# A change to a kernel

A Trainium2 kernel in Tile. Each change is traced through the code before it is run; then its result is given, and at the end why.

## The inputs

From the reference program:

~~~python
D_MODEL = 1024
BATCH = 1
SEQ = 512
DEPTH = 2
GRID_W = 64
CTX_LEN = 256
D_MIX = D_MODEL
CONV_W = D_MIX // 4
CONV_GROUPS = 4
CONV_K = 31
GLA_W = D_MIX // 4
GLA_HEADS = 4
GLA_DV = GLA_W // GLA_HEADS
GLA_DK = GLA_DV // 2
GLA_RANK = 16
GLA_GATE_NORM = 16.0
GLA_CHUNK = 64
ATT_W = D_MIX - CONV_W - GLA_W
HEAD_DIM = 64
N_HEADS = ATT_W // HEAD_DIM
N_KV_HEADS = 2
Q_BLOCK = 128
ROPE_BASE = 10000.0
ROT_FREQS = HEAD_DIM // 4
D_FF = 2816
N_MOD = 9
EPS = 1e-6
IN_SIZES = (CONV_W, CONV_W, GLA_HEADS * GLA_DK, GLA_HEADS * GLA_DK, GLA_W, GLA_W,
            GLA_RANK, GLA_RANK, ATT_W, N_KV_HEADS * HEAD_DIM, N_KV_HEADS * HEAD_DIM)
IN_WIDTH = sum(IN_SIZES)
kernel_name = "hymba_style_conv_gla_gqa_macaron_dit"
_drawn_inputs = setup_inputs
def setup_inputs(seed: int = 0) -> dict:
    key = jax.random.key(seed)
    ks = jax.random.split(key, 20)
    nrm = lambda k, shape, s: jax.random.normal(k, shape, jnp.float32) * s
    D = D_MODEL
    return {
        "x": nrm(ks[0], (BATCH, SEQ, D), 1.0),
        "c": nrm(ks[1], (BATCH, D), 1.0),
        "ctx": nrm(ks[2], (BATCH, CTX_LEN, D), 1.0),
        "c_ctx": nrm(ks[3], (D,), 1.0),
        "w_ada": nrm(ks[4], (DEPTH, D, N_MOD * D), 0.5 * D ** -0.5),
        "b_ada": nrm(ks[5], (DEPTH, N_MOD * D), 0.02),
        "g_norm": 1.0 + nrm(ks[6], (DEPTH, 3, D), 0.02),
        "w_ffn_in": nrm(ks[7], (DEPTH, 2, D, 2 * D_FF), D ** -0.5),
        "w_ffn_out": nrm(ks[8], (DEPTH, 2, D_FF, D), D_FF ** -0.5),
        "w_in": nrm(ks[9], (DEPTH, D, IN_WIDTH), D ** -0.5),
        "w_out": nrm(ks[10], (DEPTH, D_MIX, D), D_MIX ** -0.5),
        "w_dw": nrm(ks[11], (DEPTH, CONV_K, CONV_W), CONV_K ** -0.5),
        "b_dw": nrm(ks[12], (DEPTH, CONV_W), 0.02),
        "conv_norm_g": 1.0 + nrm(ks[13], (DEPTH, CONV_W), 0.02),
        "conv_norm_b": nrm(ks[14], (DEPTH, CONV_W), 0.02),
        "w_gla_gate": nrm(ks[15], (DEPTH, 2, GLA_RANK, GLA_HEADS * GLA_DK), GLA_RANK ** -0.5),
        "b_gla_gate": nrm(ks[16], (DEPTH, 2, GLA_HEADS * GLA_DK), 0.1),
        "gla_norm_g": 1.0 + nrm(ks[17], (DEPTH, GLA_HEADS, GLA_DV), 0.02),
        "q_norm_g": 1.0 + nrm(ks[18], (DEPTH, HEAD_DIM), 0.02),
        "k_norm_g": 1.0 + nrm(ks[19], (DEPTH, HEAD_DIM), 0.02),
    }
def setup_inputs(seed=0):
    import zlib
    import numpy as np
    out = dict(_drawn_inputs(seed))
    spreads = {}
    factors = {'ctx': 2.811,
     'g_norm': 6.318,
     'b_dw': 43.465,
     'conv_norm_g': 64.0,
     'conv_norm_b': 64.0,
     'b_gla_gate': 8.0,
     'gla_norm_g': 8.0,
     'q_norm_g': 8.0,
     'k_norm_g': 8.0}
    for name, (base, spread) in spreads.items():
        noise = np.random.default_rng([zlib.crc32(name.encode()), seed]).standard_normal(out[name].shape)
        drawn = base * np.exp(spread * noise) if base else spread * noise
        out[name] = __import__('jax').numpy.asarray(drawn.astype(out[name].dtype))
    for name, factor in factors.items():
        out[name] = (out[name] * factor).astype(out[name].dtype)
    return out
~~~

## The kernel

This version passes the check below. Parts that the changes do not touch are left out, as marked.

~~~python
import collections
import itertools
from contextlib import ExitStack
import concourse.bass as bass
import concourse.tile as tile
from concourse import mybir
from concourse._compat import with_exitstack
F32 = mybir.dt.float32
F32R = mybir.dt.float32r
I32 = mybir.dt.int32
AF = mybir.ActivationFunctionType
ALU = mybir.AluOpType
AX = mybir.AxisListType
PSUM = bass.MemoryType.PSUM
P = 128
D = 1024
KT = D // P
NX = 512
NCT = 256
T = NX + NCT
DEPTH = 2
FT = 22
N_MOD = 9
CONV_K = 31
EPS = 1e-6
TOKW = 416
O_BADA = 0
O_GN = 72
O_WDW = O_GN + 24
O_BDW = O_WDW + 62
O_CNG = O_BDW + 2
O_CNB = O_CNG + 2
O_GLG = O_CNB + 2
O_QN = O_GLG + 2
O_KN = O_QN + 1
CSTS = O_KN + 1
O_WG = CSTS
CSTW = O_WG + 256
G_ID = 0
G_CEN = 128
G_HM = 256
G_SEL = 260
G_UM = 262
G_ONE = 390
G_SEV = 391
GLBS = 394
G_UF = 394
G_UB = G_UF + 128
G_SF = G_UF + 256
G_SB = G_UF + 384
G_COS = G_UF + 512
G_SIN = G_COS + 512
GLBW = G_SIN + 512
SEGX = (0, NX)
SEGC = (NX, NCT)
SLOTS = {"a": 4, "b": 4, "c": 2, "d": 6, "A": 8, "E": 5, "F": 4, "v": 1, "q": 2, "m": 4}
HOLD = 2
ORDER = ['k001k1coos2oo2r', 'k101ock0o2323soro']
PD = [0, 1, 0, 1, 2, 2, 2, 2]
GN = [13, 16, 18, 19, 22, 24]
PC = [0, 1, 0, 1, 1, 1, 1, 0]
TAPS = 16
TP = 0
CP = 6
NS = [1, 4, 5]
APS = 0
FS = [2, 2]
FP = 1
FN = 2
FSTEP = 1
AM = 0
LA = 2
HEADS = 4
RAW = 4
RING = 5
DRAW = 2
DRING = 3
@with_exitstack
def backbone_kernel(ctx: ExitStack, tc: tile.TileContext, xT_d, cT_d, wada_d, w1_d, w2_d, wt_d, wk_d, wo_d,
                    cst_d, glb_d, out_d):
    nc = tc.nc
    const = ctx.enter_context(tc.tile_pool(name="const", bufs=1))
    wp = ctx.enter_context(tc.tile_pool(name="wp", bufs=1))
    sp = ctx.enter_context(tc.tile_pool(name="sp", bufs=1))
    sm = ctx.enter_context(tc.tile_pool(name="sm", bufs=4))
    big = ctx.enter_context(tc.tile_pool(name="big", bufs=2, space=PSUM))
    sml = ctx.enter_context(tc.tile_pool(name="sml", bufs=2, space=PSUM))
    park = ctx.enter_context(tc.tile_pool(name="park", bufs=1, space=bass.MemoryType.DRAM))
    glb = const.tile([P, GLBS], F32, name="glb")
    cst = [const.tile([P, CSTS], F32, name=f"cst{l}") for l in range(DEPTH)]
    mods = [const.tile([P, 2, N_MOD * KT], F32, name=f"mods{l}") for l in range(DEPTH)]
    gs = [const.tile([P, 2, 3 * KT], F32, name=f"gs{l}") for l in range(DEPTH)]
    spad = const.tile([P, 2 * KT + 30], F32, name="spad")
    sc = spad[:, :2 * KT].rearrange("p (k v) -> p k v", v=2)
# ... lines 95 to 97 left out
    sev = glb[:, G_SEV:G_SEV + 2]
# ... lines 99 to 101 left out
    def slot(tag, name, shape=(P, T), dt=F32):
        return sp.tile(list(shape), dt, tag=tag, name=name, bufs=SLOTS[tag[0]])
    def htiles(g, name, n=T):
        hh = [slot(("aaaacddd"[k]) + g, f"{name}h{k}", (P, n), F32R) for k in range(KT)]
        hl = [slot(("bbbbcddd"[k]) + g, f"{name}l{k}", (P, n), F32R) for k in range(KT)]
        return hh, hl
    def bigt(name):
        return big.tile([P, 1024], F32, tag="big", name=name)
    def smlt(name, shape=(P, 512), tag="sml"):
        return sml.tile(list(shape), F32, tag=tag, name=name, bufs=2 if tag == "sml" else 1)
    def load(src, n=1024):
        r = wp.tile([P, 1024], F32, tag="raw", name="raw", bufs=RAW)
        nc.sync.dma_start(out=r[:, :n], in_=src)
        return r
    def load_half(src):
        r = wp.tile([P, 512], F32, tag="rawd", name="rawd", bufs=DRAW)
        nc.sync.dma_start(out=r[:, :src.shape[1]], in_=src)
        return r
    def unit(src, tag="w"):
        n = src.shape[1]
        w = wp.tile([P, 2, 512], F32R, tag=tag, name=tag, bufs=RING if tag == "w" else DRING)
        split(w[:, 0, :n], w[:, 1, :n], src)
        return w[:, 0], w[:, 1]
    def load_split(src, n=512):
        r = load(src, 2 * n)
        u = [unit(r[:, i * n:(i + 1) * n], ("w", "wd")[i]) for i in range(2)]
        return lambda k: tuple(v[:, k % 4 * P:(k % 4 + 1) * P] for v in u[k // 4])
    def split(hi, lo, src):
        nc.scalar.copy(out=hi, in_=src)
        nc.vector.tensor_tensor(out=lo, in0=src, in1=hi.bitcast(F32), op=ALU.subtract)
    def rsqrt(v, n):
        y = sm.tile([P, 12], F32, tag="rsq_y", name="rsq_y")[:, :n]
        nv = sm.tile([P, 12], F32, tag="rsq_n", name="rsq_n")[:, :n]
        a = sm.tile([P, 12], F32, tag="rsq_a", name="rsq_a")[:, :n]
# ... lines 136 to 140 left out
        for _ in range(3):
# ... lines 142 to 144 left out
        return y
    def ada_out(l, m, ks, nv, src):
        n = len(ks)
        c = m * KT + ks[0]
        for v in range(nv):
            d = mods[l][:, v, c:c + n]
            nc.vector.tensor_tensor(out=d, in0=src(v), in1=cst[l][:, O_BADA + c:O_BADA + c + n], op=ALU.add)
            if m % 3 == 1:
                e = (m // 3) * KT + ks[0]
                nc.vector.scalar_tensor_tensor(out=gs[l][:, v, e:e + n], in0=d, scalar=1.0,
                                               in1=cst[l][:, O_GN + e:O_GN + e + n], op0=ALU.add, op1=ALU.mult)
            elif m in (2, 8):
                nc.vector.tensor_scalar(out=d, in0=d, scalar1=0.5, scalar2=None, op0=ALU.mult)
    def ada(l, todo):
        work = [(m, half, b) for m in todo for half in range(2) for b in range(2)]
        def fetch(m, half, b):
            rs = [slot("m", "adaw", (P, 512)) for _ in range(4)]
            for k, r in enumerate(rs):
                nc.sync.dma_start(out=r, in_=wada_d[l, m, 4 * b + k, :, half * 512:(half + 1) * 512])
            return rs
        nxt = fetch(*work[0])
        yield
        for i, (m, half, b) in enumerate(work):
            nv = 1 if l == DEPTH - 1 and m >= 5 else 2
            if b == 0:
                ps = smlt("adaps", tag="ao")
            for k, r in enumerate(nxt):
                nc.tensor.matmul(out=ps[32 * k:32 * k + 32, :], lhsT=spad[:, 2 * (4 * b + k):][:, :32], rhs=r, start=b == 0,
                                 stop=b == 1, skip_group_check=True, tile_position=(0, 32 * k))
            if i + 1 < len(work) and b == 0:
                nxt = fetch(*work[i + 1])
            if b == 1:
                a = slot("q", "adasb", (P, 512))
                nc.scalar.copy(out=a, in_=ps)
                if i + 1 < len(work):
                    nxt = fetch(*work[i + 1])
                yield
                ps = smlt("adapt", tag="ao")
                for s in range(4):
                    nc.tensor.matmul(out=ps[:, 2 * s:2 * s + 2], lhsT=a[:, s * P:(s + 1) * P], rhs=sev,
                                     start=True, stop=True, skip_group_check=True)
                ada_out(l, m, range(4 * half, 4 * half + 4), nv, lambda v: ps[:, v:8:2])
            yield
    def ada_first(l):
        cT = slot("c2", "cT", (P, KT, 2))
        nc.sync.dma_start(out=cT, in_=cT_d)
        nc.sync.dma_start(out=cst[l], in_=cst_d[l][:, :CSTS])
        nc.sync.dma_start(out=glb[:, :P], in_=glb_d[:, :P])
        nc.sync.dma_start(out=glb[:, G_ONE:], in_=glb_d[:, G_ONE:GLBS])
        nc.scalar.activation(out=sc, in_=cT, func=AF.Silu)
        nc.vector.memset(spad[:, 2 * KT:], 0.0)
        tags = itertools.cycle(["a2"] * 4 + ["b2"] * 4 + ["d2"] * 6 + ["a1"] * 4 + ["b1"] * 4 + ["d1"] * 6)
        for m in (1, 0):
            ps = smlt("adaps", tag=("ao", "pj")[m])
            for k in range(KT):
                for half in range(2):
                    r = slot(next(tags), "adaw", (P, 512))
                    nc.sync.dma_start(out=r, in_=wada_d[l, m, k, :, half * 512:(half + 1) * 512])
                    for s in range(4):
                        c = 2 * (4 * half + s)
                        nc.tensor.matmul(out=ps[:, c:c + 2], lhsT=r[:, s * P:(s + 1) * P], rhs=sc[:, k, :],
                                         start=(k == 0 and c == 0), stop=(k == KT - 1), skip_group_check=True)
            ada_out(l, m, range(KT), 2, lambda v: ps[:, v:2 * KT:2])
            yield
    def chain(*gens):
        for g in gens:
            yield from g
    def advance(gen, n=1):
        for _ in range(n):
            if next(gen, StopIteration) is StopIteration:
                return
    xt = [None] * KT
    class Stats:
        def __init__(self):
            self.acc = {}
            self.last = {}
            self.n = collections.Counter()
# ... lines 222 to 235 left out
        def spread(self, seg, st=None):
# ... lines 237 to 249 left out
            var = sm.tile([P, 4], F32, tag="var", name="var")
# ... lines 251 to 258 left out
    class Norm(Stats):
        def __init__(self, l, j, g):
            super().__init__()
            self.l, self.j, self.g = l, j, g
            self.hh = None
            self.pending = iter(())
        def feed(self, seg, k, j):
            done = self.square(seg, k)
            if seg == SEGX:
                advance(self.pending, PD[j])
            if done:
                advance(self.pending, KT)
                self.pending = self.finish(seg)
                if seg == SEGX:
                    advance(self.pending, KT + 2)
# ... lines 274 to 292 left out
    class Combos(Stats):
        TAGS = {"b": ["a2"] * 4 + ["b2"] * 4, "13": ["d2"] * 4 + ["c1"] * 2 + ["d1"] * 2, "24": ["a1"] * 4 + ["b1"] * 4,
                "22": ["d1"] * 4}
        def __init__(self, l, j, nh, room):
            super().__init__()
            self.l, self.j, self.nh, self.w = l, j, nh, nh + 2
            self.r = slot("v", "rinv", (P, 2, self.w))
            nc.gpsimd.memset(self.r[:, :, nh:], 1.0)
            self.factor = [self.factors(0)]
            self.x = {n: [None] * 4 for n in ("11", "21", "22", "T1", "T2", "T3", "T4")}
            self.b, self.room = {}, ("F", room)
            self.have = collections.Counter()
            self.steps = 0
            self.todo = []
        def half(self, h):
            return (h * self.nh, self.nh)
        def parts(self, h):
            a, b = h * self.nh, (h + 1) * self.nh
            return [(t, n, v) for t, n, v in ((a, min(b, NX) - a, 0), (max(a, NX), b - max(a, NX), 1)) if n > 0]
        def feed(self, h, k, j):
            if self.square(self.half(h), k) and h == 0:
                self.later(2, lambda: advance(self.factor[0]))
                self.later(5, lambda: advance(self.factor[0], 2))
            l, nh = self.l, self.nh
            i, p = divmod(k, 4)
            if (h, p) not in self.b:
                self.b[h, p] = slot(self.room[h], f"h{h}", (P, 2, self.w))
            a = self.b[h, p]
            for t, n, v in self.parts(h):
                o = t - h * nh
                nc.scalar.activation(out=a[:, i, o:o + n], in_=xt[k][:, t:t + n], func=AF.Copy,
                                     scale=gs[l][:, v, self.j * KT + k:self.j * KT + k + 1])
            c = 3 * self.j * KT + k
            nc.scalar.copy(out=a[:, i, nh:], in_=mods[l][:, v, c:c + 1].to_broadcast([P, 2]))
            self.have[h, p] += 1
            if self.have[h, p] == 2:
                self.combine(h, p)
            self.step()
        def later(self, n, act):
            self.todo.append((self.steps + n, act))
        def step(self):
            self.steps += 1
            due = [t for t in self.todo if t[0] < self.steps]
            self.todo = [t for t in self.todo if t[0] >= self.steps]
            for _, act in sorted(due, key=lambda t: t[0]):
                act()
        def factors(self, h, st=None):
            yield from self.spread(self.half(h), st)
            nc.scalar.copy(out=self.r[:, h, :self.nh], in_=self.rb[:, :self.nh])
            yield
        def pair(self, lag, name, src, tags, names, p):
            shape = (P, len(names), self.w)
            made = []
            def high():
                made.extend(slot(t, name + "hl"[i], shape, F32R) for i, t in enumerate(tags))
                nc.scalar.copy(out=made[0], in_=src)
                for e, n in enumerate(names):
                    self.x[n][p] = made[0][:, e], made[1][:, e]
            def low():
                nc.vector.tensor_tensor(out=made[1], in0=src, in1=made[0].bitcast(F32), op=ALU.subtract)
            self.later(lag, high)
            self.later(lag + 1, low)
        def combine(self, h, p):
            a = self.b[h, p]
            tags = {n: t[2 * p:2 * p + 2] for n, t in self.TAGS.items()}
            if h == 0:
                self.pair(0, "xb", a, tags["b"], ("11", "21"), p)
                return
            b = self.b[0, p]
            t = []
            def sums():
                t.append(slot("E", "t13", (P, 2, self.w)))
                nc.vector.tensor_tensor(out=t[0][:, 0], in0=a[:, 0], in1=b[:, 0], op=ALU.subtract)
                nc.gpsimd.tensor_tensor(out=b[:, 0], in0=a[:, 1], in1=t[0][:, 0], op=ALU.subtract)
                nc.vector.tensor_tensor(out=t[0][:, 1], in0=a[:, 1], in1=a[:, 0], op=ALU.subtract)
                nc.gpsimd.tensor_tensor(out=b[:, 1], in0=b[:, 1], in1=b[:, 0], op=ALU.subtract)
                self.pair(1, "xt", t[0], tags["13"], ("T1", "T3"), p)
            self.later(1, sums)
            self.single(2, a, p)
            self.pair(3, "xt", b, tags["24"], ("T2", "T4"), p)
        def single(self, lag, a, p):
            made = []
            def high():
                made.append(slot(self.TAGS["22"][p], "x22", (P, 2, self.w), F32R))
                nc.scalar.copy(out=made[0][:, 0], in_=a[:, 1])
                self.x["22"][p] = made[0][:, 0], made[0][:, 1]
            def low():
                nc.vector.tensor_tensor(out=made[0][:, 1], in0=a[:, 1], in1=made[0][:, 0].bitcast(F32),
                                        op=ALU.subtract)
            self.later(lag, high)
            self.later(lag + 1, low)
    def mm3(outs, w, m, segs, first, last):
        for o, (t0, n) in zip(outs, segs):
            nc.tensor.matmul(out=o, lhsT=w[0], rhs=m[0][:, t0:t0 + n], start=first, stop=False)
        for o, (t0, n) in zip(outs, segs):
            nc.tensor.matmul(out=o, lhsT=w[0], rhs=m[1][:, t0:t0 + n], start=False, stop=False)
        for o, (t0, n) in zip(outs, segs):
            nc.tensor.matmul(out=o, lhsT=w[1], rhs=m[0][:, t0:t0 + n], start=False, stop=last)
    def add_gated(l, mod, d, seg, o):
        t0, n = seg
        for a, b, v in ((t0, min(t0 + n, NX), 0), (max(t0, NX), t0 + n, 1)):
            if b > a:
                x = xt[d][:, a:b]
                nc.vector.scalar_tensor_tensor(out=x, in0=o[:, a - t0:b - t0],
                                               scalar=mods[l][:, v, mod * KT + d:mod * KT + d + 1],
                                               in1=x, op0=ALU.mult, op1=ALU.add)
# ... lines 399 to 403 left out
        def add(f, r):
            seq.append(("p", f, r))
            seq.extend(late)
            late.clear()
# ... lines 408 to 425 left out
    PLAN = plan()
    class Feed:
        def __init__(self, l, i):
            self.units = collections.deque()
            self.free = 0
            self.early = True
            self.src = self.ups(l, i)
            self.dunits = collections.deque()
            self.dsrc = self.downs(l, i)
        def fill(self, n):
            if self.early:
                self.early = False
                next(self.src)
            for _ in range(n):
                u = next(self.src, None)
                if u is None:
                    self.free += 1
                else:
                    self.units.append(u)
        def dfill(self, n):
            for _ in range(n):
                u = next(self.dsrc, None)
                if u is not None:
                    self.dunits.append(u)
        def get(self, n):
            return [self.units.popleft() for _ in range(n)]
        def dget(self, n):
            return [self.dunits.popleft() for _ in range(n)]
        def downs(self, l, i):
            lo, hi = slice(0, 512), slice(512, 1024)
            groups = [(fs, c) for n in range(FT // 2 - 2) for fs in [(2 * n, 2 * n + 1)] for c in (lo, hi)]
            groups = [(f, c) for fs, c in groups for f in fs] + [(f, lo) for f in range(FT - 4, FT - 1)]
            load = lambda n: load_half(w2_d[l, i, groups[n][0], :, groups[n][1]])
            r = [load(n) for n in range(DRAW)]
            for n in range(len(groups)):
                u = unit(r.pop(0), "wd")
                if n + DRAW < len(groups):
                    r.append(load(n + DRAW))
                yield u
        def ups(self, l, i):
            lo, hi = slice(0, 512), slice(512, 1024)
            pool = lambda out, a, b, op=ALU.subtract: nc.gpsimd.tensor_tensor(out=out, in0=a, in1=b, op=op)
            raws, s1 = {}, {}
            loads = [("h", f) for f in range(HEADS)] + [("u", f) for f in range(FT)]
            made = itertools.count()
            def stage(n):
                while len(raws) <= n and len(raws) < len(loads):
                    kind, f = loads[len(raws)]
                    raws[kind, f] = [load(w1_d[l, i, f])] + ([load(w1_d[l, i, FT + f])] if kind == "u" else [])
            def sums(f):
                if f >= FT or f in s1:
                    return
                ra, ru = raws["u", f]
                s1[f] = slot("q", "s1", (P, 512))
                pool(s1[f], ru[:, lo], ru[:, hi], ALU.add)
                pool(ru[:, lo], ra[:, lo], ru[:, lo])
                if f < HEADS:
                    pool(ra[:, lo], s1[f], ra[:, lo])
                    pool(ra[:, hi], ra[:, hi], ra[:, lo])
            def one(f, r):
                ra, ru = raws["u", f]
                if r == 0:
                    u = unit(ra[:, lo])
                    pool(ra[:, lo], s1[f], ra[:, lo])
                elif r == 1:
                    u = unit(ra[:, hi])
                    pool(ra[:, hi], ra[:, hi], ra[:, lo])
                else:
                    u = unit({2: s1[f], 3: ra[:, lo], 4: ru[:, lo], 5: ra[:, hi], 6: ru[:, hi]}[r])
                return u
            stage(HEADS - 1)
            yield
            for item in PLAN:
# ... lines 499 to 510 left out
                elif item[0] == "p":
# ... lines 512 to 516 left out
                    if r == 4 and f % 2 == 1 and f + 2 == FT - 1:
                        stage(HEADS + f + 1)
                        sums(f + 1)
                    elif r == 4 and f > 1 and f + 1 < FT:
                        sums(f + 1)
            rs = []
            for n, (f, c) in enumerate([(FT - 1, lo)] + [(f, hi) for f in range(FT - 4, FT)]):
                rs.append(load(w2_d[l, i, f, :, c], 512))
                if n:
                    yield unit(rs.pop(0)[:, :512])
            yield unit(rs.pop(0)[:, :512])
    ends_of = {}
    def ffn(l, i, cb, segs, fill, after, feed, nxt):
        j = 2 * i
        nh, wd = cb.nh, cb.w
        x = cb.x
        rf = [cb.r[:, h] for h in range(2)]
        n1 = [(a - nh, n, v) for a, n, v in cb.parts(1)]
        ends = ends_of[l, i]
        held = [0]
        def release(n):
            feed.fill(held[0])
            held[0] = n
        def prod(o, b, start, post=None):
            (hi, lo), = feed.get(1)
            for p in range(4):
                ws = slice(p * P, (p + 1) * P)
                for e, (w, m) in enumerate(((hi, b[p][0]), (hi, b[p][1]), (lo, b[p][0]))):
                    nc.tensor.matmul(out=o, lhsT=w[:, ws], rhs=m, start=start and p == 0 and e == 0,
                                     stop=p == 3 and e == 2, skip_group_check=True)
            if post is not None:
                post()
            release(1)
        add = lambda out, a, b: nc.vector.tensor_tensor(out=out, in0=a, in1=b, op=ALU.add)
        mul = lambda out, a, b: nc.vector.tensor_tensor(out=out, in0=a, in1=b, op=ALU.mult)
        silu = lambda a, bias: nc.scalar.activation(out=a, in_=a, func=AF.Silu, bias=bias)
        gate = lambda u, bias, v: nc.vector.scalar_tensor_tensor(out=u, in0=u, scalar=bias, in1=v, op0=ALU.add,
                                                                 op1=ALU.mult)
        steps = 2 + 6 * fill[1]
        early = 7 if (l, i) == (0, 0) else 0
        ticks = [0, 0]
        def tick():
            ticks[0] += 1
            n, first = ticks[0], 2 * HEADS + 8
            if n <= first:
                n = early * n // first
            else:
                n = min(steps, early + (steps - early) * (n - first) // 190)
            advance(fill[0], n - ticks[1])
            ticks[1] = n
        class Up:
            def __init__(self, f, e, banks):
                self.f, self.banks = f, banks
                self.y = slot("F", "upy", (P, 2, wd))
                self.z = slot("F", "upz", (P, 2, wd))
                self.own = e is None
                self.v0 = self.y[:, 0] if e is None else e[:, 1]
                if e is not None:
                    nc.scalar.copy(out=banks[0], in_=e[:, 0])
            def product(self, r):
                a, b, c, d = self.banks
                y, z, v0 = self.y, self.z, self.v0
                o, name = ((a, "11"), (b, "21"), (d, "T1"), (a, "T2"), (a, "T3"), (c, "22"), (a, "T4"))[r]
                prod(o, x[name], r in (0, 2))
                if r == 0:
                    nc.scalar.copy(out=b, in_=a)
                elif r == 1:
                    mul(v0, b, rf[0])
                elif r == 2:
                    nc.scalar.copy(out=z[:, 1], in_=d)
                    if b is not None and self.own:
                        silu(v0[:, :nh], v0[:, nh:nh + 1])
                elif r == 3:
                    add(c, a, z[:, 1])
                elif r == 4:
                    add(z[:, 1], a, z[:, 1])
                    mul(z[:, 1], z[:, 1], rf[1])
                elif r == 5:
                    mul(y[:, 1], c, rf[1])
                else:
                    for t, n, v in n1:
                        silu(y[:, 1, t:t + n], (y[:, 1] if v else v0)[:, nh:nh + 1])
                    mul(z[:, 0], a, rf[0])
                    gate(z[:, 0, :nh], z[:, 0, nh:nh + 1], v0[:, :nh])
                    for t, n, v in n1:
                        gate(z[:, 1, t:t + n], z[:, v, nh:nh + 1], y[:, 1, t:t + n])
            def pair(self):
                t = ("E", "c2", "E", "d2")[self.f % 4]
                gh = slot(t, "gh", (P, 2, nh), F32R)
                gl = slot(t, "gl", (P, 2, nh), F32R)
                split(gh, gl, self.z[:, :, :nh])
                return tuple(v.rearrange("p a n -> p (a n)") for v in (gh, gl))
        def down_seg(w, g, d, seg, tag):
            o = smlt("dn", tag=tag)
            ds = slice(d % 4 * P, (d % 4 + 1) * P)
            for q in range(len(w)):
                mm3([o[:, :seg[1]]], (w[q][0][:, ds], w[q][1][:, ds]), g[q], [seg], q == 0, q == len(w) - 1)
            add_gated(l, 3 * j + 2, d, seg, o)
        flip = itertools.cycle(["sml", "pj", "sml"])
        w = [None]
        def down(g, d):
            if d % 4 == 0:
                w[0] = feed.dget(2)
            for seg in segs:
                down_seg(w[0], g, d, seg, next(flip))
            if d % 4 == 3:
                feed.dfill(2)
        def tail(g):
            release(0)
            w = [feed.dget(3) + feed.get(1), feed.get(4)]
            for e, seg in enumerate(ends):
                for n, d in enumerate(range(KT) if e == 0 else (4, 5, 0, 6, 1, 7, 2, 3)):
                    down_seg(w[d // 4], g, d, seg, ("sml", "pj", "sml", "ao")[d % 4])
                    if nxt is not None and e == 1 and n == 2:
                        nxt.fill(0)
                    if nxt is not None and e == 1 and n == 6:
                        nxt.fill(RING)
                    after(seg, d, n)
        with tc.manual_schedule():
            feed.dfill(DRING)
            head = {}
            t0 = bigt("up")
            for f in range(HEADS):
                o = t0[:, :wd] if f == 3 else smlt("up", tag=("sml", "sml", "pj")[f])[:, :wd]
                e = slot(("c2", "c2", "d2", "d2")[f], "head", (P, 2, wd))
                head[f] = e, o
                prod(o, x["11"], True)
                nc.scalar.copy(out=e[:, 0], in_=o)
                if f == 2:
                    advance(cb.factor[0], 3)
                cb.step()
                tick()
            for f in range(HEADS):
                e, o = head[f]
                prod(o, x["21"], False, lambda: mul(e[:, 1], o, rf[0]))
                silu(e[:, 1, :nh], e[:, 1, nh:nh + 1])
                if f == 1:
                    t1 = bigt("up")
                    cb.factor.append(cb.factors(1, t1[:, :512]))
                    advance(cb.factor[1])
                cb.step()
                tick()
            while cb.todo:
                cb.step()
            main = [t[:, c:c + wd] for t in (t0, t1) for c in (0, 512)]
            def mark(banks):
                for o in banks:
                    nc.tensor.matmul(out=o, lhsT=x["11"][0][0][:, :P], rhs=x["11"][0][0], start=True, stop=True,
                                     skip_group_check=True)
            mark([main[n] for n in (0, 1, 3)])
            g, ups = {}, {}
            turn = 0
            for item in PLAN[2 * HEADS:]:
                kind, f, *r = item
                if kind == "p":
                    if f not in ups:
                        if f in (1, FT - 1):
                            banks = [smlt("upb", tag=t)[:, :wd] for t in ("sml", "sml", "pj", "ao")[:3 + (f > 1)]]
                            mark(banks)
                            banks[1:1] = [None] * (f == 1)
                        else:
                            banks = [main[n] for n in ((0, 2, 3, 1), (2, 0, 1, 3))[turn % 2]]
                            turn += 1
                        if f == FT - 2:
                            advance(fill[0], 1000)
                        ups[f] = Up(f, head.pop(f)[0] if f in head else None, banks)
                    ups[f].product(r[0])
                    if item == ("p", 1, 2):
                        advance(cb.factor[1], 2)
                        mark(main[2:3])
                    if f < FT - 2:
                        tick()
                elif kind == "g":
                    g[f] = ups.pop(f).pair()
                else:
                    down((g[2 * f], g[2 * f + 1]), r[0])
                    tick()
            tail([g[f] for f in range(FT - 4, FT)])
    PJ = ("pj", "ao")
    SWAP = [(i + 16) % 32 for i in range(32)]
    def col(l, o):
        return cst[l][:, o:o + 1]
    def mix(l, nm, last, gr, new_norm, ends, feed):
        hh, hl = nm.hh, nm.hl
# ... lines 701 to 703 left out
        both = [SEGX, SEGC]
        no = sum(n for _, n in own)
        nto = no // P
        def proj(m, segs, evac, step=KT, tag=None):
            w = load_split(wt_d[l, m])
            for seg in segs:
                p = smlt("pj", tag=tag) if tag else pjt("pj")
                for k in range(KT):
                    mm3([p[:, :seg[1]]], w(k), (hh[k], hl[k]), [seg], k == 0, k == KT - 1)
                    if (k + 1) % step == 0 and k < KT - 1:
                        yield
                evac(p[:, :seg[1]], slice(seg[0], seg[0] + seg[1]))
                yield
        def pair(a, b, *more):
            todo = (a, b) + more
            gens = [proj(m, [SEGC, SEGX] if segs == both else segs, ev, 1) for m, segs, ev in todo]
            for g, (_, segs, _) in zip(gens, todo):
                if segs == both:
                    advance(g, KT)
            for _ in range(KT):
                advance(gens[0])
                advance(gens[1])
            for g in gens[2:]:
                advance(g, KT)
        flip = itertools.count()
        solo = []
        def pjt(name):
            return smlt(name, tag=PJ[1 if solo else next(flip) % 2])
        def run(gen):
            for _ in gen:
                pass
        def stats(src, nt, st):
            st = st[:, :16].rearrange("p (t h) -> p t h", h=2)
            for t in range(nt):
                nc.tensor.matmul(out=st[:, t, :], lhsT=src[:, t * P:(t + 1) * P], rhs=sel2, start=True, stop=True)
            return st
        def inv_rms(st, nt):
            var = sm.tile([P, 12], F32, tag="var12", name="var12")
            nc.vector.tensor_scalar(out=var[:, :2 * nt], in0=st[:, :nt, :].rearrange("p t h -> p (t h)"),
                                    scalar1=1.0 / 64, scalar2=EPS, op0=ALU.mult, op1=ALU.add)
            return rsqrt(var[:, :2 * nt], 2 * nt)
        def spread(r, nt):
            rb = bigt("spread")
            w = slot("F", "rexp", (P, 12, 64))
            nc.scalar.copy(out=w[:, :2 * nt, :], in_=r.unsqueeze(2).to_broadcast([P, 2 * nt, 64]))
            wv = w.rearrange("p a b -> p (a b)")
            for t in range(nt):
                nc.tensor.transpose(out=rb[:, t * P:(t + 1) * P], in_=wv[:, t * P:(t + 1) * P], identity=ident)
            return rb
        pk = park.tile([P, KT, T], F32, name=f"park{l}", tag=f"park{l}")
        for k in range(KT):
            nc.sync.dma_start(out=pk[:, k, :no], in_=xt[k][:, :no])
        csn = wp.tile([P, 1024], F32, tag="raw", name="csn", bufs=RAW)
# ... lines 757 to 770 left out
        def conv_in(c):
            sg = slot(gG, "sg")
            cv.append(slot("E", "cacc"))
            def ev_gate(p, s, sg=sg):
                nc.scalar.activation(out=sg[:, s], in_=p, func=AF.Sigmoid)
            def ev_val(p, s, sg=sg, c=c):
                dst = hx[c][:, 15:15 + NX] if s.start == 0 else hc[:, c, 15:15 + NCT]
                nc.vector.tensor_tensor(out=dst, in0=sg[:, s], in1=p, op=ALU.mult)
            return (4 + c, own, ev_gate), (2 + c, own, ev_val)
# ... lines 780 to 786 left out
        def ev_k(p, s):
            nc.scalar.activation(out=kx[:, s], in_=p, func=AF.Copy, scale=col(l, O_KN))
            nc.scalar.activation(out=tmp[:, s], in_=p, func=AF.Square)
# ... lines 790 to 808 left out
        for t in range(6):
# ... lines 810 to 812 left out
            gk = sm.tile([P, 32], F32, tag="gk", name="gk")
# ... lines 814 to 817 left out
        def vtok(t):
            return vt[t // 3][:, t % 3, :]
# ... lines 820 to 835 left out
        def lat(t, d):
            return la[t // 3][:, t % 3, d * P:(d + 1) * P]
# ... lines 838 to 852 left out
        for d in range(2):
# ... lines 854 to 858 left out
            dc = sm.tile([P, 12], F32, tag=f"dec{d}", name=f"dec{d}", bufs=1)
# ... lines 860 to 947 left out
        def gate(a):
            def ev_r(p, s):
                sr = slot("F", "sr", (P, 512))
                n = s.stop - s.start
                nc.scalar.activation(out=sr[:, :n], in_=p, func=AF.Silu)
                nc.vector.tensor_tensor(out=oT[a][:, s], in0=oT[a][:, s], in1=sr[:, :n], op=ALU.mult)
            run(proj(6 + a, own, ev_r))
        def rope(x, sh):
            nc.vector.stream_shuffle(out=sh[:, :NX], in_=x[:, :NX], mask=SWAP)
            nc.gpsimd.tensor_tensor(out=sh[:, :NX], in0=sh[:, :NX], in1=sin, op=ALU.mult)
            nc.gpsimd.tensor_tensor(out=x[:, :NX], in0=x[:, :NX], in1=cos, op=ALU.mult)
            nc.vector.tensor_tensor(out=x[:, :NX], in0=x[:, :NX], in1=sh[:, :NX], op=ALU.add)
        def copy_rows(dst, d0, src, s0, n):
            nc.sync.dma_start(out=dst[d0:d0 + 64, :n].bitcast(F32), in_=src[s0:s0 + 64, :n].bitcast(F32))
# ... lines 962 to 983 left out
        def queries(m, step=KT):
# ... lines 985 to 987 left out
            def ev_q(p, s):
                nc.scalar.activation(out=x[:, s], in_=p, func=AF.Copy, scale=col(l, O_QN))
                nc.scalar.activation(out=tmp[:, s], in_=p, func=AF.Square)
# ... lines 991 to 997 left out
            NRQ[m] = sm.tile([P, 12], F32, tag=f"rq{m}", name=f"rq{m}", bufs=1)
# ... lines 999 to 1022 left out
        def mixed():
            for t, s in zip((mh, ml), htiles(gr, "m")):
                t.extend(s)
            for a in range(2):
                split(mh[2 + a][:, :no], ml[2 + a][:, :no], oT[a][:, :no])
# ... lines 1028 to 1067 left out
        def keys(t):
            ks = both if t < 4 else [SEGC]
            return ks, ks[0][0], sum(n for _, n in ks)
        def scores(m, t, e):
            ks, k0, nk = keys(t)
            if (t, e) == (0, 0):
                sums[m] = sm.tile([P, 12], F32, tag="sums", name="sums", bufs=2)
# ... lines 1075 to 1083 left out
            mn = sm.tile([P, 1], F32, tag="mn", name="mn")
# ... lines 1085 to 1132 left out
        nh = len(heads)
# ... lines 1134 to 1148 left out
        def fill_q(i):
            if not fq:
                return
            for _ in range(FN):
                if next(fq[0][1], StopIteration) is StopIteration:
                    del fq[0]
                    if not fq:
                        solo.clear()
                        mixed()
                    return
# ... lines 1159 to 1182 left out
        def out_seg(w, d, h):
            t0, n = seg = ends[h]
            o = smlt("op", tag=("pj", "ao")[d % 2] if h else "sml")
            for k in range(KT):
                mm3([o[:, :n]], w(k), (mh[k], ml[k]), [seg], k == 0, k == KT - 1)
            add_gated(l, 5, d, seg, o)
            nx.feed(h, d, 0)
# ... lines 1190 to 1197 left out
        for h in range(2):
            for i in range(hold):
                out_seg(ws[i], order[i - hold], h)
        feed.fill(RING - len(feed.units))
        return nx
    nc.vector.memset(mods[DEPTH - 1][:, 1, 5 * KT:], 0.0)
    first = ada_first(0)
    advance(first)
    cb = Combos(0, 0, T // 2, "E")
    for k in range(KT):
        xt[k] = slot("A", f"xt{k}")
        nc.sync.dma_start(out=xt[k], in_=xT_d[:, k, :])
    advance(first, 2)
    both = [SEGX, SEGC]
    halves = [(0, T // 2), (T // 2, T // 2)]
    for l in range(DEPTH):
        ends_of[l, 0] = [SEGC, SEGX]
        ends_of[l, 1] = [SEGX] if l == DEPTH - 1 else halves
    feeds = {(l, i): Feed(l, i) for l in range(DEPTH) for i in range(2)}
    feeds[0, 0].fill(RING)
    for h in range(2):
        for k in range(KT):
            cb.feed(h, k, 0)
    nc.sync.dma_start(out=glb[:, P:G_ONE], in_=glb_d[:, P:G_ONE])
    nc.sync.dma_start(out=cst[1], in_=cst_d[1][:, :CSTS])
    none = (iter(()), 0)
    for l in range(DEPTH):
        last = l == DEPTH - 1
        nxt = Norm(l, 1, "1")
        todo = range(2, N_MOD) if l == 0 else range(5, N_MOD)
        ffn(l, 0, cb, both, (ada(l, todo), len(todo)), nxt.feed, feeds[l, 0], None)
        cb = mix(l, nxt, last, "1", lambda: Combos(l, 2, NX // 2 if last else T // 2, "E"),
                 [(0, NX // 2), (NX // 2, NX // 2)] if last else halves, feeds[l, 1])
        if not last:
            lazy = []
            def after(seg, d, j):
                if not lazy:
                    lazy.append(Combos(l + 1, 0, T // 2, "b1"))
                lazy[0].feed(int(seg[0] > 0), d, j)
            ffn(l, 1, cb, both, (ada(1, range(5)), 5), after, feeds[l, 1], feeds[l + 1, 0])
            cb = lazy[0]
        else:
            def store(seg, d, j):
                t0, n = seg
                nc.sync.dma_start(out=out_d[:, d, t0:t0 + n], in_=xt[d][:, t0:t0 + n])
            ffn(l, 1, cb, [SEGX], none, store, feeds[l, 1], None)
def _layout(inputs):
# ... lines 1245 to 1269 left out
    cst = np.zeros((DEPTH, P, CSTW), np.float32)
    for l in range(DEPTH):
# ... lines 1272 to 1277 left out
        c[:, O_QN] = np.tile(g["q_norm_g"][l], 2)
        c[:, O_KN] = np.tile(g["k_norm_g"][l], 2)
# ... lines 1280 to 1290 left out
    half = (i[:, None] // 64) == (i[None, :] // 64)
# ... lines 1292 to 1311 left out
def kernel(**inputs):
# ... lines 1313 to 1317 left out
    for name, a in _layout(inputs).items():
        arrays[f"in_{name}_dram"] = a
        args.append(nc.dram_tensor(f"in_{name}_dram", a.shape, mybir.dt.from_np(a.dtype), kind="ExternalInput").ap())
    args.append(nc.dram_tensor("out_0_dram", (P, KT, NX), F32, kind="ExternalOutput").ap())
# ... lines 1322 to 1327 left out
~~~

## The check

Each version is built for the chip and then run in the instruction-level simulator with its race detector on. The run must end, and the outputs must be finite and agree with the reference within bounds. A version can fail by a data race, a semaphore race, a deadlock, NaN or inf, wrong values, a read of memory that it has not written, or a refusal by the build. The simulator fills memory that was never written with NaN and refuses most reads of bytes that still belong to an earlier tile. Tile gives a tile its slot at its first write; tiles of one tag take their slots in the order in which the code first writes them, while other ready work may be reordered; a deadlock over slots is found when the kernel is built.

## Change 1, to the kernel above

~~~diff
--- before.py
+++ after.py
@@ -193,18 +193,25 @@
         nc.sync.dma_start(out=glb[:, G_ONE:], in_=glb_d[:, G_ONE:GLBS])
         nc.scalar.activation(out=sc, in_=cT, func=AF.Silu)
         nc.vector.memset(spad[:, 2 * KT:], 0.0)
-        tags = itertools.cycle(["a2"] * 4 + ["b2"] * 4 + ["d2"] * 6 + ["a1"] * 4 + ["b1"] * 4 + ["d1"] * 6)
-        for m in (1, 0):
-            ps = smlt("adaps", tag=("ao", "pj")[m])
-            for k in range(KT):
-                for half in range(2):
-                    r = slot(next(tags), "adaw", (P, 512))
-                    nc.sync.dma_start(out=r, in_=wada_d[l, m, k, :, half * 512:(half + 1) * 512])
-                    for s in range(4):
-                        c = 2 * (4 * half + s)
-                        nc.tensor.matmul(out=ps[:, c:c + 2], lhsT=r[:, s * P:(s + 1) * P], rhs=sc[:, k, :],
-                                         start=(k == 0 and c == 0), stop=(k == KT - 1), skip_group_check=True)
-            ada_out(l, m, range(KT), 2, lambda v: ps[:, v:2 * KT:2])
+        tags = iter(["a2"] * 4 + ["b2"] * 4 + ["d2"] * 6 + ["a1"] * 4 + ["b1"] * 4 + ["d1"] * 6 + ["E"] * 4)
+        for half in range(2):
+            for m in (1, 0):
+                tag = "pj" if m > half else "ao"
+                ps = smlt("adaps", tag=tag)
+                for b in range(2):
+                    rs = [slot(next(tags), "adaw", (P, 512)) for _ in range(4)]
+                    for k, r in enumerate(rs):
+                        nc.sync.dma_start(out=r, in_=wada_d[l, m, 4 * b + k, :, half * 512:(half + 1) * 512])
+                    for k, r in enumerate(rs):
+                        nc.tensor.matmul(out=ps[32 * k:32 * k + 32, :], lhsT=spad[:, 2 * (4 * b + k):][:, :32], rhs=r,
+                                         start=b == 0, stop=b == 1, skip_group_check=True, tile_position=(0, 32 * k))
+                a = slot("q", "adasb", (P, 512))
+                nc.scalar.copy(out=a, in_=ps)
+                ps = smlt("adapt", tag=tag)
+                for s in range(4):
+                    nc.tensor.matmul(out=ps[:, 2 * s:2 * s + 2], lhsT=a[:, s * P:(s + 1) * P], rhs=sev,
+                                     start=True, stop=True, skip_group_check=True)
+                ada_out(l, m, range(4 * half, 4 * half + 4), 2, lambda v: ps[:, v:8:2])
             yield
     def chain(*gens):
         for g in gens:
@@ -293,8 +300,9 @@
     class Combos(Stats):
         TAGS = {"b": ["a2"] * 4 + ["b2"] * 4, "13": ["d2"] * 4 + ["c1"] * 2 + ["d1"] * 2, "24": ["a1"] * 4 + ["b1"] * 4,
                 "22": ["d1"] * 4}
-        def __init__(self, l, j, nh, room):
+        def __init__(self, l, j, nh, room, apart=False):
             super().__init__()
+            self.apart = apart
             self.l, self.j, self.nh, self.w = l, j, nh, nh + 2
             self.r = slot("v", "rinv", (P, 2, self.w))
             nc.gpsimd.memset(self.r[:, :, nh:], 1.0)
@@ -325,7 +333,12 @@
             c = 3 * self.j * KT + k
             nc.scalar.copy(out=a[:, i, nh:], in_=mods[l][:, v, c:c + 1].to_broadcast([P, 2]))
             self.have[h, p] += 1
-            if self.have[h, p] == 2:
+            if self.apart and h == 0:
+                if i == 0:
+                    self.x["11"][p], self.x["21"][p] = zip(*[[v[:, e] for e in range(2)] for v in (
+                        slot(t, "xb" + c, (P, 2, self.w), F32R) for t, c in zip(self.TAGS["b"][2 * p:], "hl"))])
+                split(*self.x[("11", "21")[i]][p], a[:, i])
+            elif self.have[h, p] == 2:
                 self.combine(h, p)
             self.step()
         def later(self, n, act):
@@ -432,6 +445,7 @@
             self.src = self.ups(l, i)
             self.dunits = collections.deque()
             self.dsrc = self.downs(l, i)
+            self.dearly = True
         def fill(self, n):
             if self.early:
                 self.early = False
@@ -443,6 +457,9 @@
                 else:
                     self.units.append(u)
         def dfill(self, n):
+            if self.dearly:
+                self.dearly = False
+                next(self.dsrc)
             for _ in range(n):
                 u = next(self.dsrc, None)
                 if u is not None:
@@ -457,6 +474,7 @@
             groups = [(f, c) for fs, c in groups for f in fs] + [(f, lo) for f in range(FT - 4, FT - 1)]
             load = lambda n: load_half(w2_d[l, i, groups[n][0], :, groups[n][1]])
             r = [load(n) for n in range(DRAW)]
+            yield
             for n in range(len(groups)):
                 u = unit(r.pop(0), "wd")
                 if n + DRAW < len(groups):
@@ -526,7 +544,7 @@
                     yield unit(rs.pop(0)[:, :512])
             yield unit(rs.pop(0)[:, :512])
     ends_of = {}
-    def ffn(l, i, cb, segs, fill, after, feed, nxt):
+    def ffn(l, i, cb, segs, fill, after, feed, nxt, between=None):
         j = 2 * i
         nh, wd = cb.nh, cb.w
         x = cb.x
@@ -559,7 +577,7 @@
             ticks[0] += 1
             n, first = ticks[0], 2 * HEADS + 8
             if n <= first:
-                n = early * n // first
+                n = max(early * n // first, ticks[1])
             else:
                 n = min(steps, early + (steps - early) * (n - first) // 190)
             advance(fill[0], n - ticks[1])
@@ -606,11 +624,13 @@
                 gl = slot(t, "gl", (P, 2, nh), F32R)
                 split(gh, gl, self.z[:, :, :nh])
                 return tuple(v.rearrange("p a n -> p (a n)") for v in (gh, gl))
+        def down_part(o, w, g, d, seg, qs):
+            ds = slice(d % 4 * P, (d % 4 + 1) * P)
+            for q in qs:
+                mm3([o[:, :seg[1]]], (w[q][0][:, ds], w[q][1][:, ds]), g[q], [seg], q == 0, q == len(w) - 1)
         def down_seg(w, g, d, seg, tag):
             o = smlt("dn", tag=tag)
-            ds = slice(d % 4 * P, (d % 4 + 1) * P)
-            for q in range(len(w)):
-                mm3([o[:, :seg[1]]], (w[q][0][:, ds], w[q][1][:, ds]), g[q], [seg], q == 0, q == len(w) - 1)
+            down_part(o, w, g, d, seg, range(len(w)))
             add_gated(l, 3 * j + 2, d, seg, o)
         flip = itertools.cycle(["sml", "pj", "sml"])
         w = [None]
@@ -626,8 +646,17 @@
             w = [feed.dget(3) + feed.get(1), feed.get(4)]
             for e, seg in enumerate(ends):
                 for n, d in enumerate(range(KT) if e == 0 else (4, 5, 0, 6, 1, 7, 2, 3)):
-                    down_seg(w[d // 4], g, d, seg, ("sml", "pj", "sml", "ao")[d % 4])
+                    if e == 0 and d == 0:
+                        o = [smlt("dn", tag=t) for t in ("sml", "pj")]
+                        for v in range(2):
+                            down_part(o[v], w[0], g, v, seg, (0, 1))
+                    if e == 0 and d < 2:
+                        down_part(o[d], w[0], g, d, seg, (2, 3))
+                        add_gated(l, 3 * j + 2, d, seg, o[d])
+                    else:
+                        down_seg(w[d // 4], g, d, seg, ("sml", "pj", "sml", "ao")[d % 4])
                     if nxt is not None and e == 1 and n == 2:
+                        nxt.dfill(0)
                         nxt.fill(0)
                     if nxt is not None and e == 1 and n == 6:
                         nxt.fill(RING)
@@ -642,18 +671,30 @@
                 head[f] = e, o
                 prod(o, x["11"], True)
                 nc.scalar.copy(out=e[:, 0], in_=o)
+                if between is not None:
+                    continue
                 if f == 2:
                     advance(cb.factor[0], 3)
+                elif f == 3:
+                    t1 = bigt("up")
+                    cb.factor.append(cb.factors(1, t1[:, :512]))
+                    advance(cb.factor[1])
                 cb.step()
                 tick()
+            if between is not None:
+                between()
+                advance(fill[0])
+                ticks[1] = 1
+                advance(cb.factor[0], 3)
+                t1 = bigt("up")
+                cb.factor.append(cb.factors(1, t1[:, :512]))
+                advance(cb.factor[1])
             for f in range(HEADS):
                 e, o = head[f]
                 prod(o, x["21"], False, lambda: mul(e[:, 1], o, rf[0]))
                 silu(e[:, 1, :nh], e[:, 1, nh:nh + 1])
-                if f == 1:
-                    t1 = bigt("up")
-                    cb.factor.append(cb.factors(1, t1[:, :512]))
-                    advance(cb.factor[1])
+                if f == 2:
+                    advance(cb.factor[1], 2)
                 cb.step()
                 tick()
             while cb.todo:
@@ -663,27 +704,27 @@
                 for o in banks:
                     nc.tensor.matmul(out=o, lhsT=x["11"][0][0][:, :P], rhs=x["11"][0][0], start=True, stop=True,
                                      skip_group_check=True)
-            mark([main[n] for n in (0, 1, 3)])
+            mark(main)
             g, ups = {}, {}
-            turn = 0
+            turn = itertools.cycle([(0, 2, 3, 1), (2, 0, 1, 3)])
+            def begin(f):
+                if f in (1, FT - 1):
+                    banks = [smlt("upb", tag=t)[:, :wd] for t in ("sml", "sml", "pj", "ao")[:3 + (f > 1)]]
+                    mark(banks)
+                    banks[1:1] = [None] * (f == 1)
+                else:
+                    banks = [main[n] for n in next(turn)]
+                if f == FT - 2:
+                    advance(fill[0], 1000)
+                ups[f] = Up(f, head.pop(f)[0] if f in head else None, banks)
             for item in PLAN[2 * HEADS:]:
                 kind, f, *r = item
                 if kind == "p":
+                    if r[0] == 6 and f in (1, 2):
+                        begin(f + 1)
                     if f not in ups:
-                        if f in (1, FT - 1):
-                            banks = [smlt("upb", tag=t)[:, :wd] for t in ("sml", "sml", "pj", "ao")[:3 + (f > 1)]]
-                            mark(banks)
-                            banks[1:1] = [None] * (f == 1)
-                        else:
-                            banks = [main[n] for n in ((0, 2, 3, 1), (2, 0, 1, 3))[turn % 2]]
-                            turn += 1
-                        if f == FT - 2:
-                            advance(fill[0], 1000)
-                        ups[f] = Up(f, head.pop(f)[0] if f in head else None, banks)
+                        begin(f)
                     ups[f].product(r[0])
-                    if item == ("p", 1, 2):
-                        advance(cb.factor[1], 2)
-                        mark(main[2:3])
                     if f < FT - 2:
                         tick()
                 elif kind == "g":
@@ -1203,29 +1244,37 @@
     nc.vector.memset(mods[DEPTH - 1][:, 1, 5 * KT:], 0.0)
     first = ada_first(0)
     advance(first)
-    cb = Combos(0, 0, T // 2, "E")
-    for k in range(KT):
-        xt[k] = slot("A", f"xt{k}")
-        nc.sync.dma_start(out=xt[k], in_=xT_d[:, k, :])
-    advance(first, 2)
+    cb = Combos(0, 0, T // 2, "b1", True)
     both = [SEGX, SEGC]
     halves = [(0, T // 2), (T // 2, T // 2)]
     for l in range(DEPTH):
         ends_of[l, 0] = [SEGC, SEGX]
         ends_of[l, 1] = [SEGX] if l == DEPTH - 1 else halves
     feeds = {(l, i): Feed(l, i) for l in range(DEPTH) for i in range(2)}
+    def load_x(ks):
+        for k in ks:
+            xt[k] = slot("A", f"xt{k}")
+            nc.sync.dma_start(out=xt[k], in_=xT_d[:, k, :])
+    load_x(range(4))
+    feeds[0, 0].fill(0)
+    for k in range(4):
+        cb.feed(0, k, 0)
     feeds[0, 0].fill(RING)
-    for h in range(2):
+    def between():
+        load_x(range(4, KT))
+        advance(first, 2)
+        for k in range(4, KT):
+            cb.feed(0, k, 0)
         for k in range(KT):
-            cb.feed(h, k, 0)
-    nc.sync.dma_start(out=glb[:, P:G_ONE], in_=glb_d[:, P:G_ONE])
-    nc.sync.dma_start(out=cst[1], in_=cst_d[1][:, :CSTS])
+            cb.feed(1, k, 0)
+        nc.sync.dma_start(out=glb[:, P:G_ONE], in_=glb_d[:, P:G_ONE])
+        nc.sync.dma_start(out=cst[1], in_=cst_d[1][:, :CSTS])
     none = (iter(()), 0)
     for l in range(DEPTH):
         last = l == DEPTH - 1
         nxt = Norm(l, 1, "1")
         todo = range(2, N_MOD) if l == 0 else range(5, N_MOD)
-        ffn(l, 0, cb, both, (ada(l, todo), len(todo)), nxt.feed, feeds[l, 0], None)
+        ffn(l, 0, cb, both, (ada(l, todo), len(todo)), nxt.feed, feeds[l, 0], None, between if l == 0 else None)
         cb = mix(l, nxt, last, "1", lambda: Combos(l, 2, NX // 2 if last else T // 2, "E"),
                  [(0, NX // 2), (NX // 2, NX // 2)] if last else halves, feeds[l, 1])
         if not last:
~~~

### Trace

1. Hunks in order.
 - `ada_first`: column-tiled matmuls from `spad`, loop `half` outside `m`, 32 `adaw` tiles over a2, b2, d2, a1, b1, d1, E; PSUM tags `pj`/`ao`; a `q` tile `adasb`.
 - `Combos`: `apart` makes the xb pair per k; room becomes "b1" for the first instance.
 - `Feed`: the raw down loads are issued before the first unit (`dearly`).
 - `tick`: never goes back below `ticks[1]`.
 - tail: d = 0 and 1 are interleaved in two banks; `nxt.dfill(0)`.
 - heads: `between` runs after the four x11 products; t1 and `factor[1]` move earlier; `mark(main)` covers all four banks; `begin` starts f = 2, 3 earlier.
 - top level: x loads and feeds are divided around `between`.

2. `ada_first` indices. `spad` has 46 columns; the largest slice is 2·7 = 14..45, inside. Columns 16..45 come from `nc.vector.memset(spad[:, 2 * KT:], 0.0)` and 0..15 from the Silu, both ahead of the matmuls. Rows 32k and 32k+1 hold the two vectors; the other rows are finite and `sev` selects. `sev` is glb columns 391..392, loaded by `glb[:, G_ONE:]` (390..393). The four matmuls of a round write four quadrants of one bank from row tile 0, each with its own start at b = 0; the Trainium skill's PSUM page states the zero region as bank × quadrants written, so none clears another. All 128 rows are written before `nc.scalar.copy(out=a, in_=ps)`. Formula matches `ada`.

3. Tags: 4+4+6+4+4+6+4 = 28+4 = 32; uses 2·2·2·4 = 32, so `next(tags)` does not run dry. Half 0 takes a2, b2, d2 and two a1; half 1 the rest. The `yield` sits at the `half` level, so one advance gives mods and gs columns 0..3 for m = 1 and 0. `cb.feed(0, k, 0)` for k = 0..3 reads only `gs[..., k]` and `mods[..., k]`. Columns 4..7 come in `between` by `advance(first, 2)` before `for k in range(4, KT)`. Every reader has its writer.

4. PSUM in `between`. The heads hold sml, sml, pj and t0, because x21 continues in the same banks. Half 1: m = 1 gives `1 > 1` false, so ao; m = 0 also ao. Each ao tile is read by the copy or `ada_out` before the next is written. No held bank is asked for.

5. Does `factor[0]` find a PSUM tile there? Its `spread` with st None now runs with sml and pj held, whereas before it ran ahead of the heads. The body of `spread` is left out. The printed order puts `t1 = bigt("up")` after `advance(cb.factor[0], 3)`, which leaves one big tile and ao free while it runs. Nothing printed shows a request for sml or pj; this stays a risk, not a finding.

6. `apart`. For p and i = 0: hi tile tag `TAGS["b"][2p]`, lo tile 2p+1. The inner lists are [hi0, hi1], [lo0, lo1]; zip gives (hi0, lo0) for "11" and (hi1, lo1) for "21". `split(*..., a[:, i])` writes 386 columns, after the activations and the two bias columns. k = 0..3 fills "11" for all p, which is all that the x11 heads read; k = 4..7 fills "21" in `between`, before x21. `combine` is still called for h = 1, and `b[0, p]` has both planes by then.

7. Room "b1": four `b[1, p]` fill all four slots, and "24" for p = 2 wants two more. Timing: p = 1 combines at feed 5 and its last read (`single` low) is at 8; p = 2's high is at 9. p = 0 is earlier still. p = 3's high is at 10, p = 2's low at 9. So the old tiles' readers precede the new writes. adaw b1 tiles of half 1 are read earlier in `between`. E: four adaw of five slots, gone before `t13`.

8. Slot q: `adasb` in `between` needs one of two. The four head products give fills 0+1+1+1, so eight units exist, the eight head halves. If both s1[0] and s1[1] were already live, their releases would come only from unit 9 on and a deadlock would follow. u1's raw needs the raws of h2 and h3 free, that is units 7 and 8, so s1[1] before the generator resumes after unit 8 looks unlikely. The deciding part of `ups` is left out; not closed, not shown to fail.

9. Sync queue: `between` loads x 4..7 and adaw after raw loads whose slots depend on units 0..7 and so on x11 products only. x11 does not need the later x. No cycle appears. glb columns P..389 were also loaded after the h = 1 feeds before, so the steps of `factor[0]` read nothing newly late.

10. Ticks: in the `between` path `advance(fill[0])` does the fetch step and `ticks[1] = 1`. On tick 1, max(7·1//16, 1) = 1, advance by 0. At tick 7 it is 3: one `adasb`, at a product later than before. At tick 16 it is 7. The rest runs as before, and `advance(fill[0], 1000)` finishes.

11. `mark(main)`: main[2] was left until product (1, 2) because `factor[1]` used t1's first bank. Now three advances (1, then 2 at f == 2) end before the mark; the earlier code also gave three, so the copy to r is done. main[0] is the f = 3 head's bank, already read by `mul`. All wd columns get their bits set.

12. `begin(2)` before product (1, 6): f = 1 uses sml, sml, pj; f = 2's a is main[2], whose last use was the marks. `begin(3)` before product (2, 6): f = 2 has a, c, d = main[2], main[1], main[3]; f = 3's a is main[0], f = 2's unused b. The Scalar copy therefore hits no live bank. The `turn` sequence is f = 0, 2, 3 as before. F slots are not taken early, as y and z are first written in `product`. `plan` is left out; a double begin would need f + 1 started before (f, 6).

13. Tail: o[0] in sml, o[1] in pj; parts q 0, 1 for both, then 2, 3. start only at q = 0 and stop at q = 3, in different banks. d ≥ 2 takes `down_seg`. Values unchanged.

14. `dearly`: 39 down units; 3 + 18·2 = 39 made before the tail, so both rawd slots have had their readers when `nxt.dfill(0)` loads two. The later `dfill(DRING)` goes on from the yield with `r` intact.

15. Weighing: no printed line leads to a failure. The riskiest new access is the half-1 ada work in `between` with held banks, closed by `tag = "pj" if m > half else "ao"`. What remains is a deadlock over a slot in `spread` or `ups`, whose bodies are left out. Forecast: the version passes, and deadlock is the first alternative.

Verdict before the run: it passes the check (chance of passing: 74 in 100).

### Result

The version passed the check.

## Why change 1 passed

A near version deadlocked:

~~~text
DeadlockException: Deadlock detected!
Tile t13_516 (needed by I-517, InstTensorTensor from kernel.py::378) is waiting for a slot of tag 'E' of pool 'sp' (bufs=5); all of that tag's slots are held by h1_438, h1_445, h1_476, h1_483, t13_503.
Tile adaw_722 (needed by I-726, InstDMACopy from kernel.py::163) is waiting for a slot of tag 'm' of pool 'sp' (bufs=4); all of that tag's slots are held by adaw_542, adaw_543, adaw_544, adaw_545.
If the tiles on a line above must be live at the same time, raise bufs= for their tag or give some of them another tag.
  line 1371, in kernel: with tile.TileContext(nc) as tc:
~~~

From that version to this one:

~~~diff
--- before.py
+++ after.py
@@ -1245,5 +1245,5 @@
     first = ada_first(0)
     advance(first)
-    cb = Combos(0, 0, T // 2, "E", True)
+    cb = Combos(0, 0, T // 2, "b1", True)
     both = [SEGX, SEGC]
     halves = [(0, T // 2), (T // 2, T // 2)]
~~~

The weak place is the storage of the four `h1` tiles, because `between()` now feeds half 1 inside `with tc.manual_schedule():`. Likely, code order there is the queue order; the code and the message point to it, but no printed page defines the call.

In the near version `h1` and `t13` share `E`, which has five slots. Let S be the step count when p = 0 combines, at k = 4. `sums` for p = 0 runs at S+2 and takes the fifth slot. `sums` for p = 1 runs at S+3 and needs a sixth. The first releases come later on the same Vector queue: `single`'s `low` for p = 0 at S+4, and the `low` that reads `t13` of p = 0 at S+5. The write waits for reads behind it, which fits `t13_516` and its five holders. The `m` line is likely a consequence.

With "b1", `E` holds only the four `t13` tiles once the `adaw` tiles have been read. `b1` is reused safely: p = 0 and p = 1 are last read at S+4 and S+5, and p = 2's pair writes at S+6 and S+7.

The earlier kernel also used "E", but fed this instance before `ffn`, outside the block, where ready work may be reordered. Its instance fed from `tail` already used "b1".

On a chip. No chip run of this version is shown, and a pass in the simulator leaves that open.

The trace in hindsight. Step 7 decided the case: its feed numbers recount correctly (p = 1 last read at 8, p = 2's high at 9, p = 2's low at 9, p = 3's high at 10), and it puts `t13` alone in `E` after the `adaw` tiles. It did not say that the manual schedule likely makes this order binding, nor that "E" would need a sixth slot; step 15 named the PSUM work in `between` as the riskiest instead. Steps 5, 8 and 12 rested on left-out lines of `spread`, `ups` and `plan`. The pass settles steps 5 and 8: no slot deadlock arises there in the build.

To carry over. When tile work moves into a manually scheduled block, count each tag's live tiles at every first write in code order, and check that, where both are on the same engine's queue, the read that frees a slot stands earlier in code than the write that needs it.
